# A change to a kernel

A Trainium2 kernel in raw Bass. Each change is traced through the code before it is run; then its result is given, and at the end why.

## The inputs

From the reference program:

~~~python
D_MODEL = 2048
BATCH = 1
SEQ = 512
DEPTH = 2
N_MEM = 256
Q_BLOCK = 128
RMS_EPS = 1e-6
NEG_INF = -1e30
MAX_POS_OFFSET = 1024
S5_WIDTH = 1024
S5_GROUP = 16
S5_GROUPS = S5_WIDTH // S5_GROUP
S5_STATE = 64
S5_DT_MIN = 1e-3
S5_DT_MAX = 1e-1
FOX_HEADS = 8
FOX_HEAD_DIM = 128
FOX_WIDTH = FOX_HEADS * FOX_HEAD_DIM
FOX_FORGET_BIAS = 2.0
MEM_HEADS = 4
MEM_HEAD_DIM = 128
MEM_WIDTH = MEM_HEADS * MEM_HEAD_DIM
MLA_HEADS = 8
MLA_Q_RANK = 512
MLA_KV_RANK = 512
MLA_NOPE = 128
MLA_ROPE = 64
MLA_V = 128
MLA_WIDTH = MLA_HEADS * MLA_V
ROPE_THETA = 10000.0
NSA_HEADS = 8
NSA_KV_GROUPS = 2
NSA_HEAD_DIM = 128
NSA_WIDTH = NSA_HEADS * NSA_HEAD_DIM
NSA_KV = NSA_KV_GROUPS * NSA_HEAD_DIM
NSA_CMP_LEN = 32
NSA_CMP_STRIDE = 16
NSA_CMP_HIDDEN = 256
NSA_SLC_BLOCK = 64
NSA_SLC_TOPK = 16
NSA_WINDOW = 512
FORCE_SCORE = 1e6
T5_BUCKETS = 32
T5_MAX_DIST = 1024
N_EVEN = (DEPTH + 1) // 2
N_ODD = DEPTH // 2
EVEN_IN = sum(EVEN_SPLITS)
ODD_IN = sum(ODD_SPLITS)
~~~

The reference program's inputs, by name, type and shape:

~~~text
x: float32 [1, 512, 2048]
mem: float32 [1, 256, 2048]
positions: int32 [1, 512]
norm_g: float32 [2, 2048]
mem_norm_g: float32 [2048]
final_norm_g: float32 [2048]
t5_table: float32 [32, 8]
w_out: float32 [2, 2560, 2048]
mem_w_kv: float32 [2, 2048, 1024]
even_w_in: float32 [1, 2048, 7176]
s5_lam_re: float32 [1, 64, 64]
s5_lam_im: float32 [1, 64, 64]
s5_log_dt: float32 [1, 64]
s5_b_re: float32 [1, 64, 64, 16]
s5_b_im: float32 [1, 64, 64, 16]
s5_c_re: float32 [1, 64, 16, 64]
s5_c_im: float32 [1, 64, 16, 64]
s5_d: float32 [1, 64, 16]
s5_w_glu: float32 [1, 1024, 1024]
fox_b_f: float32 [1, 8]
odd_w_in: float32 [1, 2048, 6744]
mla_g_cq: float32 [1, 512]
mla_g_ckv: float32 [1, 512]
mla_w_uq: float32 [1, 512, 1536]
mla_w_ukv: float32 [1, 512, 2048]
nsa_cmp_pe: float32 [1, 2, 32, 128]
nsa_cmp_w1: float32 [1, 2, 4096, 256]
nsa_cmp_w2: float32 [1, 2, 256, 128]
~~~

## The kernel

This version passes the check below. Parts that the changes do not touch are left out, as marked.

~~~python
import numpy as np
import math
from contextlib import ExitStack
import concourse.bass as bass
from concourse import mybir
F32 = mybir.dt.float32
F32R = mybir.dt.float32r
I32 = mybir.dt.int32
BF16 = mybir.dt.bfloat16
ACT = mybir.ActivationFunctionType
ALU = mybir.AluOpType
AX = mybir.AxisListType.X
ds = bass.ds
P = 128
D = 2048
T = 512
# ... lines 17 to 19 left out
TT = T // P
# ... lines 21 to 27 left out
RAW = 4
COLS = 512
# ... lines 30 to 41 left out
def build(nc, a):
    x, mem = a["x"][0], a["mem"][0]
    out = a["out"][0]
    with ExitStack() as ctx:
        def sb(name, shape, dt=F32):
            return ctx.enter_context(nc.sbuf_tensor(name, shape, dt))
        def sem(name):
            return ctx.enter_context(nc.semaphore(name))
        def dram(name, shape, dt=F32):
            return nc.dram_tensor(name, shape, dt, kind="Internal").ap()
        yE = dram("yE", (EVEN_IN, T))
        yO = dram("yO", (ODD_IN, T))
        uD = dram("uD", (T, 1024))
        vE = dram("vE", (T, 1024))
        vO = dram("vO", (T, 512))
        hA = [dram(f"hA{l}", (T, D)) for l in range(2)]
        kmD = [dram(f"kmD{l}", (512, NMEM)) for l in range(2)]
        vmD = [dram(f"vmD{l}", (NMEM, 512)) for l in range(2)]
        wraw = sb("wraw", [P, RAW, 2, COLS])
        wsp = sb("wsp", [P, RAW, 2, 2, COLS], F32R)
        A = sb("A", [P, 40, T], F32R)
        stage = sb("stage", [P, 4, COLS])
        S = sb("S", [P, 16384])
        ident = sb("ident", [P, P])
# ... lines 66 to 69 left out
        PS = ctx.enter_context(nc.psum_tensor("PS", [P, 8, 512], F32))
        w_loaded = [sem(f"w_loaded{i}") for i in range(RAW)]
# ... lines 72 to 96 left out
        def job(name, w, k_tiles, chunks, cols=COLS, nf=4, mode="F", n=T, hi=0, lo=16, to_stage=True, parts=None, turned=(), spc=None):
            spc = spc or k_tiles // 2
            j = dict(name=name, w=w.rearrange("(k p) n -> p k n", p=P), spc=spc, chunks=chunks, cols=cols,
                     nf=nf, mode=mode, n=n, hi=hi, turned=turned, lo=lo, stage=to_stage, parts=parts or [(0, chunks, 0)],
                     first_free=list(last_free), **{k + "0": v for k, v in count.items()})
            last = chunks - 1 if to_stage else chunks - 1 - (chunks - 1) % 2
            for f in range(nf):
                last_free[f] = count["bank"] + nf * last + f + 1
            count["slot"] += spc * chunks
            count["bank"] += nf * chunks
            count["done"] += (nf - 1) * chunks
            if to_stage:
                count["stored"] += chunks
            plan.append(j)
            return j
        for l in range(2):
            job(f"memk{l}", mwk[l][:, 0:512], KD, 1, mode="F", n=NMEM)
            job(f"memv{l}", mwk[l][:, 512:1024], KD, 1, mode="T", nf=2)
        w_even = a["even_w_in"][0]
        E0 = job("E0", w_even, KD, 2, mode="T")
        E1 = job("E1", w_even, KD, 12, parts=[(0, 8, 1024), (8, 12, 1032)], turned=(6, 7))
        banks_of_e1 = list(last_free)
        E2 = job("E2", w_even[:, 5120:5128], KD, 1, cols=8, nf=1, spc=1)
        last_free[:] = banks_of_e1
        GLU = job("GLU", a["s5_w_glu"][0], 8, 2, hi=32, lo=8, to_stage=False)
        OUT0A = job("OUT0A", a["w_out"][0][0:1024, :], 8, 4, mode="T", hi=0, lo=KM)
        OUT0B = job("OUT0B", a["w_out"][0][1024:MIX, :], KM - 8, 4, mode="T", hi=8, lo=KM + 8, to_stage=False)
        w_odd = a["odd_w_in"][0]
# ... lines 125 to 131 stand in the diff
        def gate_raw(q):
            return wraw[:, q, 0, 0:8 * KD].rearrange("p (k c) -> p k c", c=8)
        def gate_split(q, part):
            return wsp[:, q, 0, 0, 0:16 * KD].rearrange("p (k c) -> p k c", c=16)[:, :, 8 * part:8 * part + 8]
        def sp_slot(sp, j, c, s, n, q, rounds, early, part0):
# ... lines 137 to 142 stand in the diff
            if j is O2:
                sp.dma_start(wraw[:, q, :, 0:64], j["w"][:, 2 * s:2 * s + 2, 1024:1088]).then_inc(w_loaded[q], 16)
                sp.dma_start(wraw[:, q, :, 64:88], j["w"][:, 2 * s:2 * s + 2, 4672:4696]).then_inc(w_loaded[q], 16)
                return
            if j is O1 and isinstance(c, int) and c in (5, 6):
                for half in range(2):
                    sp.dma_start(wraw[:, q, :, 256 * half:256 * half + 256],
                                 j["w"][:, 2 * s:2 * s + 2, ds(3648 + 512 * half + 256 * (c - 5), 256)]).then_inc(w_loaded[q], 16)
                return
            sp.dma_start(wraw[:, q, :, 0:j["cols"]],
                         j["w"][:, 2 * s:2 * s + 2, ds(col, j["cols"])]).then_inc(w_loaded[q], 16)
        def act_slot(act, j, n, q, rounds, early):
# ... lines 155 to 160 stand in the diff
            act.wait_ge(w_loaded[q], rounds * 16 + 16 * (1 + halves))
            if not early:
                act.wait_ge(slot_used, n - 3)
            if j is E2:
                nc.scalar.activation(gate_split(q, 0), gate_raw(q), ACT.Copy).then_inc(w_hi, 1)
                return
            nc.scalar.activation(wsp[:, q, 0, :, 0:j["cols"]], wraw[:, q, :, 0:j["cols"]], ACT.Copy).then_inc(w_hi, 1)
        def dve_slot(dve, j, n, q):
            dve.wait_ge(w_hi, n + 1)
            if j is E2:
                nc.vector.tensor_tensor(gate_split(q, 1), gate_raw(q), gate_split(q, 0).bitcast(F32), ALU.subtract).then_inc(w_lo, 1)
                return
            nc.vector.tensor_tensor(wsp[:, q, 1, :, 0:j["cols"]], wraw[:, q, :, 0:j["cols"]],
                                    wsp[:, q, 0, :, 0:j["cols"]].bitcast(F32), ALU.subtract).then_inc(w_lo, 1)
        def pe_part(pe, j, c, s, n, q, free, bank, m0, m1):
            turned = j["mode"] == "T" or (isinstance(c, int) and c in j["turned"])
            nf = j["nf"]
            for m in range(m0, m1):
                kk, f, i = m // (3 * nf), m // 3 % nf, m % 3
                if s == j["spc"] - 1:
                    kk, f = m // 3 % 2, m // 6
                kt = 2 * s + kk
                wp, ap = ((0, j["hi"]), (0, j["lo"]), (1, j["hi"]))[i]
                if m == 0:
                    pe.wait_ge(w_lo, n + 1)
                if j is OUT0A and c == 0:
                    pass
                elif kk == 0 and s == 0 and i == 0 and free[f] is not None:
                    pe.wait_ge(banks_free, free[f])
                if j["name"][:3] == "mem":
                    tile, o = (24 if ap == j["lo"] else 32) + kt // 2, kt % 2 * NMEM
                else:
                    tile, o = ap + kt, 0
                if turned:
                    lhs = A[:, tile, o + f * P:o + f * P + P]
                    rhs = wsp[:, q, wp, kk, :]
                    dst = PS[:, bank + f, :]
                else:
                    lhs = wsp[:, q, wp, kk, f * P:f * P + min(P, j["cols"])]
                    rhs = A[:, tile, o:o + j["n"]]
                    dst = PS[0:min(P, j["cols"]), bank + f, 0:j["n"]]
                mm = nc.tensor.matmul(dst, lhs, rhs, start=(s == 0 and kk == 0 and i == 0),
                                      stop=(s == j["spc"] - 1 and kk == 1 and i == 2))
                if s == j["spc"] - 1 and kk == 1 and i == 2 and f < nf - 1:
# ... lines 205 to 209 left out
        def chunk_slots(j, c):
            for s in range(j["spc"]):
                base = j["slot0"] + s
                if isinstance(c, int):
                    n = base + c * j["spc"]
                    yield s, n, n % RAW, n // RAW, n < RAW
                else:
                    assert j["spc"] % RAW == 0
                    yield s, c * j["spc"] + base, base % RAW, c * (j["spc"] // RAW) + base // RAW, False
        def sp_chunk(sp, j, c, part0=None):
            for s, n, q, r, early in chunk_slots(j, c):
                sp_slot(sp, j, c, s, n, q, r, early, part0)
        def pe_free(j, c):
# ... lines 223 to 229 left out
            if j is GLU and c == 1:
                free[0] = E2["bank0"] + 1
            return free, second
        def pe_rows_last(pe, j, c, held):
            slots = list(chunk_slots(j, c))
            for s, n, q, r, early in slots[:-held]:
                pe_slot(pe, j, c, s, n, q, pe_free(j, c)[0], 4)
            for f in range(4):
                for s, n, q, r, early in slots[-held:]:
                    if f == 0:
                        pe.wait_ge(w_lo, n + 1)
                    for m in range(6):
                        kk, i = m // 3, m % 3
                        wp, ap = ((0, j["hi"]), (0, j["lo"]), (1, j["hi"]))[i]
                        mm = nc.tensor.matmul(PS[:, 4 + f, :], A[:, ap + 2 * s + kk, f * P:f * P + P], wsp[:, q, wp, kk, :], start=False,
                                              stop=(s == j["spc"] - 1 and m == 5))
# ... lines 246 to 256 left out
        def pe_forget_gates(pe):
            n = E2["slot0"]
# ... lines 259 to 261 left out
            order = list(range(8, KD)) + list(range(8))
            for kt in order:
                first, last = kt == order[0], kt == order[-1]
                for low in ((False, True) if first else (True, False)):
                    rows, ap = (8, E2["lo"]) if low else (16, E2["hi"])
                    mm = nc.tensor.matmul(PS[0:rows, 4, :], both[:, kt, 0:rows], A[:, ap + kt, :], start=(first and not low),
# ... lines 268 to 271 left out
        yF = dram("yF", (2, 8, T))
# ... lines 273 to 278 left out
        def act_evac(act, j, c, func=ACT.Copy, scale=1.0):
            if not (isinstance(c, int) and c * 1 + j["stored0"] == 0):
                act.wait_ge(stored, c * 16 + j["stored0"] * 16)
            for f in range(j["nf"]):
                if f < j["nf"] - 1:
                    act.wait_ge(bank_done, c * (j["nf"] - 1) + (j["done0"] + f + 1))
                else:
                    act.wait_ge(slot_used, c * j["spc"] + (j["slot0"] + j["spc"]))
                n = j["n"] if j["mode"] == "F" else COLS
                rows, bank = (16, 4) if j is E2 else (min(P, j["cols"]), f)
                nc.scalar.activation(stage[0:rows, f, 0:n], PS[0:rows, bank, 0:n], func, scale=scale).then_inc(banks_free, 1)
            act_store(act, j, c)
        def act_chunk(act, j, c, pending, hook=None, split=0):
            for s, n, q, r, early in chunk_slots(j, c):
                if s == min(3, j["spc"] - 1):
                    pending()
                if s >= split:
                    act_slot(act, j, n, q, r, early)
                if hook:
# ... lines 298 to 303 stand in the diff
            name = j["name"]
            rows = lambda v: v.rearrange("(f p) t -> p f t", p=P)
            if name[:3] == "mem":
                return rows((kmD if name[3] == "k" else vmD)[int(name[4])])
            if name == "E0":
                return rows(uD[:, c * COLS:(c + 1) * COLS])
            if name == "E1":
                return rows(yE[ds(c * COLS + 1024, COLS), :])
            if name == "O1":
                return rows(yO[ds(c * COLS, COLS), :])
# ... lines 314 to 320 stand in the diff
            n = j["n"] if j["mode"] == "F" else COLS
            src = stage[:, 0:j["nf"], 0:n] if j["cols"] >= P else stage[0:16 if j is E2 else j["cols"], 0, 0:n]
            act.dma_start(store_rows(j, c), src).then_inc(stored, 16)
        hrows = S[:, 0:8192].rearrange("p (t d) -> p t d", t=4)
        junk = PS[:, 4:8, :]
# ... lines 326 to 342 left out
        def act_square_part(act, v, c):
            for t in range(4):
# ... lines 345 to 347 left out
                nc.scalar.activation(s_tile(14336 + 512 * t), hrows[:, t, c * COLS:(c + 1) * COLS], ACT.Square,
# ... lines 349 to 352 left out
        def act_tile(act, v, k):
# ... lines 354 to 356 left out
            nc.scalar.activation(normed(v, k, False), PS[:, 4 + k % 4, 0:v["tiles"] * P], ACT.Copy,
                                 scale=gcol[:, v["g"], k:k + 1]).then_inc(nt_hi, 1)
        PIECES = (slice(0, 512), slice(512, D))
        def act_scale(act, v, i, piece):
            act.wait_ge(rows_ok, ROWS0[v["k"]] + 1)
            cs = PIECES[piece]
            nc.scalar.activation((scaled if v["k"] == 2 else hrows)[:, i, cs], hrows[:, i, cs], ACT.Copy, scale=small[:, 20 + i:21 + i]).then_inc(rows_act, 1)
# ... lines 364 to 373 left out
        def first_slots(j):
            return list(chunk_slots(j, 0))
# ... lines 376 to 386 left out
        def act_row_root(act, v, t):
            act.wait_ge(banks_free, v["out"]["bank0"] + 13 + t)
            act.wait_ge(sq_done, v["sq0"] + 9 + t)
            nc.scalar.activation(s_tile(14336 + 512 * t), hrows[:, t, 3 * COLS:D], ACT.Square, accum_out=sqp[:, t, 3:4]).then_inc(sq_done, 1)
# ... lines 391 to 411 left out
        def act_part(act, t, c0, c1):
            o, i, r = scale_part(t, slice(c0, c1))
            nc.scalar.activation(o, i, ACT.Copy, scale=r).then_inc(rows_act, 1)
# ... lines 415 to 433 left out
        def dve_tile(dve, v, k):
            if k == 0 and v["k"] == 0:
                dve.wait_ge(gains_ok, 1)
            if k == 8 and v["k"] == 1:
                dve.wait_ge(slot_used, E0["slot0"])
# ... lines 439 to 441 left out
        def pe_tile(pe, v, k):
# ... lines 443 to 449 left out
            rows = scaled if v["k"] == 2 else hrows
            for t in range(v["tiles"]):
                mm = nc.tensor.transpose(PS[:, 4 + k % 4, t * P:(t + 1) * P], rows[:, t, k * P:(k + 1) * P], ident[:, :])
# ... lines 453 to 668 left out
        def act_prep(act, s):
            if s == 5:
                act.wait_ge(prepT, 1)
                nc.scalar.activation(prm, PS[:, 4, 0:256].rearrange("p (k j) -> p k j", k=8), ACT.Copy).then_inc(prepE, 1)
            if s == 7:
                act.wait_ge(prepT, 2)
                for i in range(2):
                    for h in range(2):
                        for e in range(2):
                            src = PS[e * 64:e * 64 + 64, 4 + 2 * i + h, :].rearrange("p (j k c) -> p j k c", j=16, k=2)[:, :, e, :]
                            nc.scalar.activation(ct[e * 64:e * 64 + 64, i, 16 * h:16 * h + 16, :], src, ACT.Copy).then_inc(prepE, 1)
# ... lines 680 to 698 left out
        def pool_powers(pool):
# ... lines 700 to 707 left out
            def tt(o, i, j_, op=ALU.mult):
                k[0] += 1
                nc.gpsimd.tensor_tensor(o, i, j_, op).then_inc(cprime, 1)
# ... lines 711 to 880 left out
        def act_u(act, m):
            act.wait_ge(u_in, 16 * (m + 1))
            act.wait_ge(*((set_pe, 3 * m - 1) if m else (cprime, 7)))
            nc.scalar.activation(Ug.rearrange("p g (s c) -> p s g c", s=8), Un.rearrange("p s (g c) -> p s g c", g=8), ACT.Copy).then_inc(set_ev, 1)
        def act_set(act, m):
# ... lines 886 to 888 left out
            for i in range(2):
                nc.scalar.activation(WT[:, i], PS[:, 4 + i, :].rearrange("p (j q) -> p j q", j=4), ACT.Copy).then_inc(set_ev, 1)
# ... lines 891 to 893 left out
            nc.scalar.activation(US, PS[:, 6, :].rearrange("p (g n) -> p g n", g=8), ACT.Copy).then_inc(set_ev, 1)
# ... lines 895 to 900 left out
        def act_x(act, m):
# ... lines 902 to 904 left out
            for e in range(2):
                q = slice(e * 64, e * 64 + 64)
                src = PS[q, 4:6, :].rearrange("p i (j e n) -> p i j e n", j=4, e=2)[:, :, :, e, :]
                nc.scalar.activation(BU[q, :, :, :], src, ACT.Copy).then_inc(x_ev, 1)
# ... lines 909 to 924 left out
        def act_y(act, m, half):
# ... lines 926 to 928 left out
            nc.scalar.activation(Yn.rearrange("p t (j e c) -> p j t e c", j=4, e=2)[:, :, :, half, :],
                                 PS[0:64, 6 + half, :].rearrange("p (j t c) -> p j t c", j=4, t=8), ACT.Copy).then_inc(yn_ev, 1)
# ... lines 931 to 937 left out
        def act_yt(act, m):
# ... lines 939 to 941 left out
            nc.scalar.activation(yT.rearrange("p (n t) -> p t n", t=8), PS[:, 4, :].rearrange("p (t n) -> p t n", t=8), ACT.Copy).then_inc(y_ev, 1)
# ... lines 943 to 997 left out
        def act_z(act, s):
# ... lines 999 to 1006 left out
            if s in (6, 7):
# ... lines 1008 to 1010 left out
                nc.scalar.activation(A[:, 32 + k:36 + k, :], zS[:, k:k + 4, :], ACT.Copy).then_inc(zhi_ok, 1)
# ... lines 1012 to 1020 left out
        def act_glu(act, c):
            for f in range(4):
                k = 4 * c + f
                act.wait_ge(*((bank_done, GLU["done0"] + 3 * c + f + 1) if f < 3 else (slot_used, GLU["slot0"] + 4 * (c + 1))))
# ... lines 1025 to 1047 left out
        def dve_forget(dve):
# ... lines 1049 to 1056 left out
            nc.vector.tensor_tensor_scan(mnS, one_sb[0:8, 0:1].broadcast_to([8, T]), mnS, 0.0, ALU.mult, ALU.add).then_inc(fch2, 1)
# ... lines 1058 to 1061 left out
        def dve_out_row(dve, j, c, h0, t):
            dve.wait_ge(*((bank_done, j["done0"] + 3 * c + t + 1) if t < 3 else (slot_used, j["slot0"] + j["spc"] * (c + 1))))
            if c == 0:
                dve.wait_ge(rows_in[t], h0 + 16)
            dst = hrows[:, t, c * COLS:(c + 1) * COLS]
            nc.vector.tensor_tensor(dst, PS[:, 4 * (c % 2) + t, :], dst, ALU.add).then_inc(banks_free, 1)
        def dve_out(dve, j, c, h0):
            for t in range(4):
                dve_out_row(dve, j, c, h0, t)
# ... lines 1071 to 1078 left out
        a_sc, a_mx, a_ex, a_rc, a_nr, a_tr, a_ev, a_pv = [sem(f"att_{n}") for n in (
            "scores", "max", "exp", "reciprocal", "normed", "turned", "turned_out", "values")]
        a_fin0, a_fin1, a_fin = [sem(f"att_{n}") for n in ("gated", "head_high", "head_low")]
        a_ld, a_vld, a_gl = [[sem(f"att_{n}{r}") for r in range(2)] for n in ("qk_in", "v_in", "gate_in")]
        class Att:
            def __init__(self, name, upp, units, tile0, n_heads, base, n_in, in_off, vt, scale):
                self.name, self.upp, self.units, self.tile0, self.heads = name, upp, units, tile0, n_heads
                self.pairs = n_heads // 2
                self.uph = upp // 2
                self.scale = scale
                self.vt = vt
                self.inp = [[s_tile(in_off + 512 * (n_in * r + i)) for i in range(n_in)] for r in range(2)]
                o = base
                nv = max(1, len(vt))
                self.v = [s_tile(o + 512 * nv * r, nv).rearrange("p (s j d) -> p s j d", s=nv, j=4) for r in range(2)]
                o += 1024 * nv
                self.p = [s_tile(o + 512 * r) for r in range(4)]
                o += 2048
                self.pt = [s_tile(o + 512 * r) for r in range(2)]
                o += 1024
                self.tmp = [s_tile(o + 512 * r) for r in range(2)]
                self.end = o + 1024
                self.b0 = HEADS0 // 2
# ... lines 1102 to 1111 stand in the diff
        def known_negative(b, k, c):
            return isinstance(b, int) and b * k + c <= 0
        def wait(eng, s_, b, k, c):
            if not known_negative(b, k, c):
                eng.wait_ge(s_, b * k + c)
        SB = (0, 1, 4, 5)
        TB = (2, 6)
        OB = (3, 7)
        def unit(t, x):
            return t.units[x % t.uph]
        def pe_scores(pe, t, b, x):
            u = unit(t, x)
            r = (x // t.uph) % 2
            bank = PS[:, SB[x % 4], :]
            if x % t.uph == 0:
                pe.wait_ge(t.ld[r], b * t.ld_inc + (t.ld_inc * (1 - t.b0) + t.ld0))
            wait(pe, t.ex, b, t.upp, x - 3)
            u["score"](pe, bank, r, b, x)
        def dve_max(dve, t, b, x):
# ... lines 1131 to 1133 left out
            dve.wait_ge(t.sc, num(b, t.upp, x + 1))
            wait(dve, t.ex, b, t.upp, x - 3)
            top = stats[:, 4 + c:5 + c]
            if u["bias"]:
                nc.vector.tensor_tensor_reduce(bank, bank, u["bias"]((x // t.uph) % 2)[:, 0:w], -1.0, 3e38, ALU.add, ALU.min,
# ... lines 1139 to 1141 left out
        def act_exp(act, t, b, x):
            u = unit(t, x)
            w, c = u["w"], x % 4
            act.wait_ge(t.mx, num(b, t.upp, x + 1))
            wait(act, t.tr, b, t.upp, x - 3)
            wait(act, t.nr, b, t.upp, x - 3)
            nc.scalar.activation(t.p[x % 4][:, 0:w], PS[:, SB[x % 4], 0:w], ACT.Exp, bias=stats[:, 4 + c:5 + c],
                                 scale=-1.0 if u["bias"] else 1.0, accum_out=stats[:, 8 + c:9 + c]).then_inc(t.ex, 1)
        def dve_recip(dve, t, b, x):
            c = x % 4
            dve.wait_ge(t.ex, num(b, t.upp, x + 1))
            wait(dve, t.nr, b, t.upp, x - 3)
            nc.vector.reciprocal(stats[:, 12 + c:13 + c], stats[:, 8 + c:9 + c]).then_inc(t.rc, 1)
        def dve_norm_p(dve, t, b, x):
            u = unit(t, x)
            w, c = u["w"], x % 4
            dve.wait_ge(t.rc, num(b, t.upp, x + 1))
# ... lines 1159 to 1163 left out
        def pe_turn(pe, t, b, x):
            u = unit(t, x)
            pe.wait_ge(t.nr, num(b, t.upp, x + 1))
            wait(pe, t.ev, b, t.upp, x - 1)
            for j_ in range(u["nb"]):
                mm = nc.tensor.transpose(PS[:, TB[x % 2], j_ * P:j_ * P + P], t.p[x % 4][:, j_ * P:j_ * P + P], ident[:, :])
            mm.then_inc(t.tr, 1)
        def act_turned(act, t, b, x):
            u = unit(t, x)
            n = u["nb"] * P
            act.wait_ge(t.tr, num(b, t.upp, x + 1))
            wait(act, t.pv, b, t.upp, x - 1)
            nc.scalar.activation(t.pt[x % 2][:, 0:n], PS[:, TB[x % 2], 0:n], ACT.Copy).then_inc(t.ev, 1)
        def pe_values(pe, t, b, x):
            u = unit(t, x)
# ... lines 1179 to 1186 stand in the diff
            for j_ in range(u["nb"]):
# ... lines 1188 to 1215 stand in the diff
            dve.wait_ge(t.pv, num(b, t.upp, t.uph * (h + 1)))
            wait(dve, t.fin, b, 2, h + 1)
            dve.wait_ge(t.gl[r], b * 16 + (16 + 16 * (h // 2) + t.gl0))
            nc.vector.tensor_tensor(t.tmp[r], PS[:, OB[r], :], t.inp[r][-1], ALU.mult).then_inc(t.fin0, 1)
            dve.wait_ge(t.fin0, num(b, 2, h + 1))
            nc.vector.tensor_copy(A[:, ds(tile, 1), :], t.tmp[r].unsqueeze(1)).then_inc(t.fin1, 1)
            dve.wait_ge(t.fin1, num(b, 2, h + 1))
            nc.vector.tensor_tensor(A[:, ds(tile + KM, 1), :], t.tmp[r].unsqueeze(1), A[:, ds(tile, 1), :].bitcast(F32),
                                    ALU.subtract).then_inc(t.fin, 1)
        LT, LV = 3, 4
        def run_pairs(eng, t, body, unrolled=False):
            body(t.b0, range(0, t.upp))
            if unrolled:
                for b in range(t.b0 + 1, t.b0 + t.pairs):
                    body(b, range(0, t.upp))
            else:
                with eng.Fori(t.b0 + 1, t.b0 + t.pairs) as b:
                    body(b, range(0, t.upp))
            body(t.b0 + t.pairs, range(0, LV + 1), tail=True)
        def pe_att(pe, t):
            def body(b, xs, tail=False):
                first = isinstance(b, int) and b == t.b0
# ... lines 1238 to 1244 stand in the diff
                        pe_values(pe, t, b, x - LV)
            run_pairs(pe, t, body)
        def dve_att_start(dve):
            for c in (0, 4):
                nc.vector.memset(stats[:, c:c + 1], 0.0).then_inc(a_fin, 1)
            dve.wait_ge(a_fin, 2)
        def dve_att(dve, t):
            def body(b, xs, tail=False):
                first = isinstance(b, int) and b == t.b0
                for x in xs:
                    last = (x >= 1 or not first) and not (tail and x >= 1)
                    if (x - LV) % t.uph == 0 and ((x - LV) // t.uph > 0 or not first):
                        dve_finish(dve, t, b, (x - LV) // t.uph - 1)
                    if not tail:
# ... lines 1259 to 1262 left out
                        dve_norm_p(dve, t, b, x - 1)
                    if first and 1 <= x < 5:
                        seq_split(dve, lambda e, n, q, r: dve_slot(e, OUT1A, n, q), SEQ1, (x - 1,))
            run_pairs(dve, t, body)
        def act_att(act, t):
# ... lines 1268 to 1275 stand in the diff
                        act_exp(act, t, b, x)
                    if first and 1 <= x < 5:
                        seq_split(act, lambda e, n, q, r: act_slot(e, OUT1A, n, q, r, False), SEQ1, (x - 1,))
            run_pairs(act, t, body)
        def pool_mla(pool, t):
            def gate(r, head, row):
# ... lines 1282 to 1302 stand in the diff
        ORDER = (3, 0, 2, 1)
        def blocks(score, v, bias=None, gate=None, full=None):
            return [dict(i=i, w=full or (i + 1) * P, nb=(full or (i + 1) * P) // P, score=score(i), v=v, bias=bias, gate=gate,
                         first=True, last=True) for i in ORDER]
        INV_SQ = 128.0 ** -0.5
        cumS = S[0:8, 15872:16384]
        cumD = dram("cumD", (8, T))
# ... lines 1310 to 1312 left out
        class Seq:
            def __init__(self, l, units, fill, resid, gap):
                self.l, self.units, self.fill, self.resid = l, units, fill, resid
                self.u0, self.h0 = ((0, 0), (UNITS0 + 32, HEADS0 + 8))[l]
# ... lines 1317 to 1321 left out
                self.steps = len(units) + LV
                span = self.steps / 4
                self.cut, self.pe_end, self.chunk_end = [], {}, []
                done = 0
                for x in range(self.steps):
# ... lines 1327 to 1344 left out
                assert at < self.steps
        def seq_fill(pe, t, m0, m1):
            j = t.fill
            while m0 < m1:
                slot = m0 // 24
                c, s = slot // j["spc"], slot % j["spc"]
                n = j["slot0"] + slot
# ... lines 1352 to 1354 left out
                if c == 0 and t.l == 1 and m0 % 24 == 0:
                    pe.wait_ge(MLA.fin, MLA.done - 6 + 2 * s)
                pe_part(pe, j, c, s, n, n % RAW, pe_free(j, c)[0], 0, m0 - 24 * slot, m2 - 24 * slot)
                m0 = m2
        def seq_split(eng, slot_fn, t, slots):
            j = t.fill
            for slot in slots:
                n = j["slot0"] + slot
                slot_fn(eng, n, n % RAW, n // RAW)
        def pe_chunk_of_heads(pe, j, fin0):
            pe.wait_ge(a_fin, fin0 + 2)
            pe_chunk(pe, j, 0, lambda s: pe.wait_ge(a_fin, fin0 + 2 * s + 4) if s < 5 else None)
        def pe_seq(pe, t):
            for x in range(t.steps):
# ... lines 1369 to 1386 left out
        def seq_turn(pe, t, x):
# ... lines 1388 to 1390 left out
            for j_ in range(u["nb"]):
                mm = nc.tensor.transpose(PS[:, 6, j_ * P:j_ * P + P], seqP[x % 4][:, j_ * P:j_ * P + P], ident[:, :])
            mm.then_inc(a_tr, 1)
        def seq_values(pe, t, x):
            u, U = t.units[x], t.u0 + x
            if u["k"] == 0:
                pe.wait_ge(a_vld[u["r"]], t.vld0 + u["vld"])
                pe.wait_ge(a_fin0, t.h0 + u["H"])
            pe.wait_ge(a_ev, U + 1)
            i = u["i"]
            for j_ in range(u["nb"]):
                mm = nc.tensor.matmul(PS[:, 7, i * P:i * P + P], u["v"](j_), seqT[x % 2][:, j_ * P:j_ * P + P],
                                      start=(j_ == 0 and u["first"]), stop=(j_ == u["nb"] - 1 and u["last"]))
            mm.then_inc(a_pv, 1)
        def act_seq(act, t):
            seq_resid_load(act, t, 0)
            for x in range(t.steps):
# ... lines 1408 to 1413 left out
            for x in range(t.steps, t.steps + 6):
# ... lines 1415 to 1422 left out
        def seq_resid_load(act, t, c):
            act.wait_ge(stored, 16 * (t.fill["stored0"] + c))
            act.dma_start(stage[:, :, :], t.resid[:, c * COLS:(c + 1) * COLS].rearrange("(f p) d -> p f d", p=P)).then_inc(resid_in, 16)
        def seq_turned(act, t, x):
# ... lines 1427 to 1431 left out
            nc.scalar.activation(seqT[x % 2][:, 0:n], PS[:, 6, 0:n], ACT.Copy).then_inc(a_ev, 1)
        def seq_exp(act, t, x):
# ... lines 1434 to 1438 left out
            nc.scalar.activation(seqP[c][:, 0:w], PS[:, 4 + x % 2, 0:w], ACT.Exp, bias=stats[:, 4 + c:5 + c],
                                 scale=-1.0 if u["bias"] is not None else 1.0, accum_out=stats[:, 8 + c:9 + c]).then_inc(a_ex, 1)
        def dve_seq(dve, t):
            j = t.fill
            for x in range(t.steps + 3):
                if x - LV in t.end:
                    seq_finish(dve, t, t.end.index(x - LV))
# ... lines 1446 to 1454 left out
        def seq_add(dve, t, c, f):
# ... lines 1456 to 1460 left out
            else:
                dve.wait_ge(slot_used, j["slot0"] + 4 * (c + 1))
            nc.vector.tensor_tensor(stage[:, f, :], PS[:, f, :], stage[:, f, :], ALU.add).then_inc(banks_free, 1)
        def seq_max(dve, t, x):
# ... lines 1465 to 1470 left out
            if u["bias"] is not None:
# ... lines 1472 to 1474 left out
        def seq_norm(dve, t, x):
# ... lines 1476 to 1483 left out
            if u["gate"] is not None:
# ... lines 1485 to 1487 left out
        def seq_finish(dve, t, H):
            G, r = t.h0 + H, H % 2
# ... lines 1490 to 1498 left out
        def pool_seq(pool, t, early=0):
            def qk(H):
                if H >= 2:
                    pool.wait_ge(a_sc, t.u0 + t.end[H - 2])
                    if t.units[t.start[H - 2]]["bias"] is not None:
# ... lines 1504 to 1509 left out
            def gate(H):
                if H >= 2:
                    pool.wait_ge(a_fin0, t.h0 + H - 1)
# ... lines 1513 to 1540 left out
        def fox_head(h):
# ... lines 1542 to 1549 left out
            def load_qk(pool, s_):
                qk = S[:, 8192 + 1536 * r:9216 + 1536 * r].rearrange("p (s t) -> p s t", s=2)
                pool.dma_start(qk, yE[2048:4096, :].rearrange("(s r) t -> r s t", s=2)[h * P:(h + 1) * P, :, :]).then_inc(s_, 16)
                pool.dma_start(cumB[r], cumD[h:h + 1, :].broadcast_to([P, T])).then_inc(s_, 16)
            def load_v(pool, s_):
                pool.dma_start(seqV[r][:, 0, :, :], vE[:, h * P:(h + 1) * P].rearrange("(j p) d -> p j d", p=P)).then_inc(s_, 16)
            return head_units(h, [dict(i=i, w=(i + 1) * P, nb=i + 1, score=score(i), v=lambda j_: seqV[r][:, 0, j_, :], bias=cumB[r][:, 0:(i + 1) * P],
                                       gate=None, first=True, last=True) for i in ORDER], ld=32 * (h // 2 + 1), vld=16 * (h // 2 + 1), vn=1,
                              out_gate=g, gate_rows=yE[5120 + h * P:5248 + h * P, :], load_qk=load_qk, load_v=load_v)
        def mem_head(l, h, y, q_row, g_row, ld0, vld0):
# ... lines 1560 to 1567 left out
            def load_qk(pool, s_):
                pool.dma_start(q, y[q_row + h * P:q_row + h * P + P, :]).then_inc(s_, 16)
                pool.dma_start(k, kmD[l][h * P:(h + 1) * P, :]).then_inc(s_, 16)
            def load_v(pool, s_):
                pool.dma_start(v, vmD[l][:, h * P:(h + 1) * P].rearrange("(j p) d -> p j d", p=P)).then_inc(s_, 16)
            return head_units(H, [dict(i=i, w=NMEM, nb=2, score=score(i), v=lambda j_: v[:, j_, :], bias=None, gate=None, first=True, last=True)
                                  for i in ORDER], ld=ld0 + 32 * (h // 2 + 1), vld=vld0 + 16 * (h // 2 + 1), vn=1,
                              out_gate=g, gate_rows=y[g_row + h * P:g_row + h * P + P, :], load_qk=load_qk, load_v=load_v)
        SEQ0 = Seq(0, [u for h in range(8) for u in fox_head(h)] + [u for h in range(4) for u in mem_head(0, h, yE, 6144, 6656, 128, 64)], OUT0A, x, 1)
# ... lines 1577 to 1583 stand in the diff
        pec = sb("pec", [P, 2, 32])
        cols = sb("cols", [P, 16])
        ones = sb("ones", [P, P])
        const_in, const_ok = sem("const_in"), sem("const_ok")
        OFF = [0, 160, 448, 864]
# ... lines 1589 to 1612 left out
        def pool_t5_loads(pool):
# ... lines 1614 to 1616 left out
            pool.dma_start(poskI, a["positions"].broadcast_to([P, T])).then_inc(t5_in, 16)
# ... lines 1618 to 1630 left out
            nc.gpsimd.tensor_copy(identB, ident[:, :]).then_inc(const_ok, 1)
# ... lines 1632 to 1651 left out
        def dve_t5_ind(dve, n):
# ... lines 1653 to 1657 left out
            for j_ in range(4):
                nc.vector.tensor_scalar(indS[n % 4][j_][:, 0:w], poskS[:, 0:w], atS[:, 4 * n + j_:4 * n + j_ + 1], None,
                                        ALU.is_le).then_inc(t5_ind, 1)
        def pe_t5(pe, n0):
            for n in (n0, n0 + 1):
# ... lines 1663 to 1667 left out
                for i in range(3):
                    for j_ in range(4):
                        nc.tensor.matmul(bank[32 * j_:32 * j_ + 32, 0:w], dB[i], indS[n % 4][j_][:, 0:w], start=(i == 0), stop=False)
                for j_ in range(4):
                    rows = slice(32 * j_, 32 * j_ + 32)
                    mm = nc.tensor.matmul(bank[rows, w - P:w], identB[:, rows], mixB[:, 112 - 16 * g:240 - 16 * g], start=False, stop=True)
                mm.then_inc(t5_pe, 1)
        def act_t5_row(act, n):
# ... lines 1676 to 1680 left out
            nc.scalar.activation(rowS[n % 2][:, 0:w], bank[:, 0:w], ACT.Copy).then_inc(t5_row, 1)
            nc.scalar.activation(rowS[n % 2][:, w:w + w // 16 - 1], bank[:, 31:w:16], ACT.Copy).then_inc(t5_row, 1)
# ... lines 1683 to 1730 left out
        def dve_x(dve):
            dve.wait_ge(cmp_in, 32)
            for k in range(2):
                raw, pe_ = rawS[k], pec[:, k, :]
                rv = bass.AP(tensor=raw.tensor, offset=raw.offset, ap=[raw.ap[0], [512, 2], [16, 31], [1, 32]])
                pv = bass.AP(tensor=pe_.tensor, offset=pe_.offset, ap=[pe_.ap[0], [0, 2], [0, 31], [1, 32]])
                nc.vector.tensor_tensor(XS[k][:, :, 0:31, :], rv, pv, ALU.add).then_inc(x_ok, 1)
# ... lines 1738 to 1760 left out
        def dve_cn_low(dve, i):
            dve.wait_ge(slot_used, O2["slot0"] + 5 + i)
# ... lines 1763 to 1803 left out
        def dve_late(dve, c, s):
            if (c, s) == (6, 6):
                dve_x(dve)
            if (c, s) == (6, 7):
                dve.wait_ge(x_ok, 4)
                nc.vector.tensor_tensor(twoS, ident[:, 0:64], ident[:, 64:128], ALU.add).then_inc(two_ok, 1)
# ... lines 1810 to 1850 left out
        def act_w1_out(act, k):
            act.wait_ge(w1_used, 4 * k + 4)
            act.wait_ge(x_ok, 4)
            nc.scalar.activation(hidS[:, k, :], PS[:, 4 + 2 * k, 0:256], ACT.Copy).then_inc(w1_out, 1)
# ... lines 1855 to 1865 left out
        def mla_score(i):
            def score(pe, bank, r, b, x):
                w = (i + 1) * P
                q, k = MLA.inp[r][0], MLA.inp[r][1]
                nc.tensor.matmul(bank[:, 0:w], q[:, i * P:i * P + P], k[:, 0:w], start=True, stop=False)
                if x % 4 == 0:
                    pe.wait_ge(rope_ok, num(b, 2, x // 4 + 3 - 2 * MLA.b0))
                half = slice(64 * r, 64 * r + 64)
# ... lines 1874 to 1880 stand in the diff
        qa, qb = s_tile(11776), s_tile(12800)
        angS, turnS = s_tile(13824), s_tile(14336)
        posrS, posrI = s_tile(14848), s_tile(15360).bitcast(I32)
        sinR, cosR = turnS, posrS
        rope_ok, rope_in, rope_t, rope_tab, kr_in = sem("rope_ok"), sem("rope_in"), sem("rope_t"), sem("rope_tab"), sem("kr_in")
        rope_ld, rope_c = sem("rope_ld"), sem("rope_c")
        def pool_rotary(pool, src, s_):
            for e in range(2):
                pool.dma_start(qa[64 * e:64 * e + 64, :], src(e, 0, 64)).then_inc(s_, 16)
                pool.dma_start(qb[64 * e:64 * e + 32, :], src(e, 32, 32)).then_inc(s_, 16)
                pool.dma_start(qb[64 * e + 32:64 * e + 64, :], src(e, 0, 32)).then_inc(s_, 16)
        def pool_rope_start(pool):
            pool.wait_ge(cn_ok, 8)
            pool.dma_start(posrI, a["positions"].broadcast_to([P, T])).then_inc(rope_in, 16)
# ... lines 1895 to 1925 left out
        def pool_rotary_load(pool, h):
            pool.wait_ge(rope_ok, 2 if isinstance(h, int) else h + 2)
            pool_rotary(pool, lambda e, o, n: quD[ds(h * 192 + (192 * e + P + o), n), :], rope_ld)
        def pool_rotary_turn(pool, h):
            static = isinstance(h, int)
# ... lines 1931 to 1942 stand in the diff
        a_tiles = lambda k, n: A[:, k:k + n, :].rearrange("p k t -> p (k t)").bitcast(F32)
        nsaQ, nsaKs, nsaKw = [[a_tiles(16 + i, 1), S[:, 8192 + 512 * i:8704 + 512 * i]] for i in range(3)]
        nsaB = [a_tiles(36, 3)[:, 0:LB], S[:, 13312:13312 + LB]]
        nsaKc = [a_tiles(39, 1)[:, 0:NPAD], S[:, 15104:15104 + NPAD]]
        nsaVc = [a_tiles(39, 1)[:, 128:256], S[:, 15136:15264]]
        nsaG = [S[:, 7680:8192], S[:, 9728:10240]]
        def nsa_head(h):
# ... lines 1950 to 1955 left out
            def load_qk(pool, s_):
                pool.dma_start(nsaQ[r], yO[1024 + h * P:1152 + h * P, :]).then_inc(s_, 16)
                for k in range(2):
                    pool.dma_start((nsaKs, nsaKw)[k][r], yO[2560 + 256 * k + grp * P:2688 + 256 * k + grp * P, :]).then_inc(s_, 16)
                pool.dma_start(nsaB[r], biasD[:, h, :]).then_inc(s_, 16)
                if h == 0:
                    pool.wait_ge(cmp_out, 32)
                pool.dma_start(nsaKc[r], cmpD[grp, :, 0:NPAD]).then_inc(s_, 16)
            def load_v(pool, s_):
                pool.dma_start(nsaVc[r], cmpD[grp, :, NPAD:]).then_inc(s_, 16)
                for k in range(2):
                    pool.dma_start(seqV[r][:, k, :, :], vO[:, 256 * k + grp * P:256 * k + grp * P + P].rearrange("(j p) d -> p j d", p=P)).then_inc(s_, 16)
            units = []
            for i in ORDER:
                w = (i + 1) * P
                for which in (0, 1, 2):
# ... lines 1972 to 1974 left out
                    units.append(dict(i=i, w=n, nb=1 if which == 2 else i + 1, score=score(i, which, n),
                                      v=(lambda j_, k=which: seqV[r][:, k, j_, :] if k < 2 else nsaVc[r]), bias=nsaB[r][:, o:o + n],
# ... lines 1977 to 1980 left out
        def pe_nsa_gates(pe):
            pe.wait_ge(glog_in, 16)
            for i in range(4):
                mm = nc.tensor.transpose(PS[:, 6, i * 24:i * 24 + 24], gateL[:, i * P:i * P + P], ident[0:24, 0:24])
# ... lines 1985 to 1991 left out
        def dve_gain(dve, c):
            if c == 0:
                dve.wait_ge(gf_in, 16)
            for t in range(4):
                dve.wait_ge(sq_done, NORMS[3]["sq0"] + 4 * c + t + 1)
                part = hrows[:, t, c * COLS:(c + 1) * COLS]
                nc.vector.tensor_tensor(part, part, gfS[:, c * COLS:(c + 1) * COLS], ALU.mult).then_inc(hg_ok, 1)
        HALF = slice(0, D // 2)
        def dve_last_row(dve, t):
# ... lines 2001 to 2004 left out
            third, last = slice(D // 2, 3 * COLS), slice(3 * COLS, D)
            nc.vector.scalar_tensor_tensor(hrows[:, t, last], hrows[:, t, last], r, gfS[:, last], ALU.mult, ALU.mult).then_inc(fin_ok, 1)
            nc.vector.tensor_scalar(hrows[:, t, third], hrows[:, t, third], r, None, ALU.mult).then_inc(fin_ok, 1)
        def act_last_row(act, t):
            act_row_root(act, NORMS[3], t)
            act.wait_ge(hg_ok, 12)
            nc.scalar.activation(hrows[:, t, HALF], hrows[:, t, HALF], ACT.Copy, scale=small[:, 20 + t:21 + t]).then_inc(fin_act, 1)
            act.wait_ge(fin_act, t + 1)
            act.dma_start(out[t * P:(t + 1) * P, HALF], hrows[:, t, HALF]).then_inc(out_sem, 16)
        def sp_out(sp):
            rest = slice(D // 2, D)
            for t in range(TT):
                sp.wait_ge(fin_ok, 2 * t + 2)
                sp.dma_start(out[t * P:(t + 1) * P, rest], hrows[:, t, rest]).then_inc(out_sem, 16)
            sp.wait_ge(out_sem, 128)
        block = ctx.enter_context(nc.Block())
        @block.sync
        def _(sp):
            for t in range(2):
                sp.dma_start(hrows[:, t, :], mem[t * P:(t + 1) * P, :]).then_inc(mem_in[t], 16)
            for j in plan:
                for c0, c1, _ in j["parts"]:
                    if j["spc"] % RAW == 0 and c1 - c0 > 2:
                        sp_chunk(sp, j, c0)
                        with sp.Fori(c0 + 1, c1) as c:
                            sp_chunk(sp, j, c, c0)
                    else:
                        for c in range(c0, c1):
                            sp_chunk(sp, j, c)
            sp_out(sp)
        @block.gpsimd
        def _(pool):
# ... lines 2037 to 2041 left out
            nc.gpsimd.memset(ident[:, :], 0.0).then_inc(ident_ok, 1)
# ... lines 2043 to 2045 left out
            nc.gpsimd.affine_select(out=ident[:, :], in_=ident[:, :], compare_op=ALU.not_equal, fill=1.0, base=0,
# ... lines 2047 to 2108 left out
            pool.wait_ge(stored, 16 * (UKV["stored0"] + 1))
# ... lines 2110 to 2117 left out
            pool.wait_ge(slot_used, OUT1A["slot0"])
            pool_seq(pool, SEQ1, 1)
            pool.wait_ge(MLA.fin, MLA.done)
            pool_seq(pool, SEQ1, 2)
            pool.wait_ge(a_fin, MLA.done + HEADS0)
# ... lines 2123 to 2206 left out
        def _(pe):
            pe.wait_ge(ident_ok, 6)
            pe.wait_ge(gains_in, 48)
            nc.tensor.transpose(PS[:, 0, 0:3 * KD], gnat, ident[0:3 * KD, 0:3 * KD]).then_inc(gains_pe, 1)
# ... lines 2211 to 2249 left out
            pe.wait_ge(MLA.fin0, 2 * MLA.b0 + 8)
# ... lines 2251 to 2256 left out
        def _(dve):
            dve.wait_ge(ident_ok, 6)
            nc.vector.tensor_copy(identR[:, :], ident[:, :]).then_inc(mask_ok, 1)
# ... lines 2260 to 2362 left out
~~~

## The check

Each version is built for the chip and then run in the instruction-level simulator with its race detector on. The run must end, and the outputs must be finite and agree with the reference within bounds. A version can fail by a data race, a semaphore race, a deadlock, NaN or inf, wrong values, a read of memory that it has not written, or a refusal by the build. The simulator fills memory that was never written with NaN and refuses most reads of bytes that still belong to an earlier tile.

## Change 1, to the kernel above

~~~diff
--- before.py
+++ after.py
@@ -125,7 +125,7 @@
         O1 = job("O1", w_odd, KD, 13, turned=(6,), parts=[(0, 2, 0), (2, 5, 1088), (5, 7, 1088), (7, 8, 2136), (8, 10, -3008), (10, 12, -424), (12, 13, 88)])
         O2 = job("O2", w_odd, KD, 1, cols=88, nf=1)
         UQ = job("UQ", a["mla_w_uq"][0], 4, 3, hi=32, lo=8)
-        UKV = job("UKV", a["mla_w_ukv"][0], 4, 4, hi=36, lo=12)
+        UKV = job("UKV", a["mla_w_ukv"][0], 4, 4, hi=36, lo=12, turned=(1, 3))
         OUT1A = job("OUT1A", a["w_out"][1][0:1024, :], 8, 4, mode="T", hi=0, lo=KM)
         OUT1B = job("OUT1B", a["w_out"][1][1024:MIX, :], KM - 8, 4, mode="T", hi=8, lo=KM + 8, to_stage=False)
         jobs = {j["name"]: j for j in plan}
@@ -137,6 +137,12 @@
             if not early:
                 sp.wait_ge(w_lo, n - 3)
             col = c * COLS + [sh for c0, c1, sh in j["parts"] if c0 <= (part0 if part0 is not None else c) < c1][0]
+            if j is UKV:
+                heads = j["w"].rearrange("p k (h e d) -> p k h e d", e=2, d=P)
+                for kk in range(2):
+                    sp.dma_start(wraw[:, q, kk, :].rearrange("p (h d) -> p h d", d=P),
+                                 heads[:, 2 * s + kk, 4 * (c // 2):4 * (c // 2) + 4, c % 2, :]).then_inc(w_loaded[q], 16)
+                return
             if j is E2:
                 sp.dma_start(gate_raw(q), j["w"]).then_inc(w_loaded[q], 16)
                 return
@@ -155,6 +161,7 @@
             halves = 0
             if isinstance(n, int):
                 pairs = list(range(O1["slot0"] + 5 * O1["spc"], O1["slot0"] + 7 * O1["spc"])) + list(range(O2["slot0"], O2["slot0"] + O2["spc"]))
+                pairs += list(range(UKV["slot0"], UKV["slot0"] + 4 * UKV["spc"]))
                 halves = len([m for m in pairs if m <= n and m % RAW == n % RAW])
             elif j is O1:
                 halves = 2 * O1["spc"] // RAW
@@ -298,6 +305,8 @@
                     hook(s)
         def store_rows(j, c):
             if c in j["turned"] if isinstance(c, int) else False:
+                if j is UKV:
+                    return vM[:, c // 2 * COLS:(c // 2 + 1) * COLS].rearrange("(f p) d -> p f d", p=P)
                 return (vE[:, (c - 6) * COLS:(c - 5) * COLS] if j is E1 else vO).rearrange("(f p) d -> p f d", p=P)
             if j["name"] in ("OUT0A", "OUT1A"):
                 return hA[j is OUT1A][:, c * COLS:(c + 1) * COLS].rearrange("(f p) d -> p f d", p=P)
@@ -314,7 +323,7 @@
             if name == "UQ":
                 return rows(quD[c * COLS:(c + 1) * COLS, :])
             if name == "UKV":
-                return rows(kvD[c * COLS:(c + 1) * COLS, :])
+                return rows(kvD[c // 2 * COLS:(c // 2 + 1) * COLS, :])
             return {"E2": yF.rearrange("g r t -> (g r) t"), "O2": yO[6656:6744, :]}[name]
         def act_store(act, j, c):
             act.wait_ge(banks_free, c * j["nf"] + (j["bank0"] + j["nf"]))
@@ -1102,10 +1111,8 @@
                 self.tile0 -= 2 * self.b0
                 self.sc, self.mx, self.ex, self.rc, self.nr, self.tr, self.ev, self.pv = a_sc, a_mx, a_ex, a_rc, a_nr, a_tr, a_ev, a_pv
                 self.fin0, self.fin1, self.fin = a_fin0, a_fin1, a_fin
-                self.vtp, self.vte = sem("v_turned"), sem("v_out")
                 self.ld, self.gl = a_ld, a_gl
                 self.ld0, self.gl0 = 16 * HEADS0, 0
-                self.v0 = -2 * self.b0
                 self.done = 2 * self.b0 + n_heads + 2
         def num(b, k, c):
             return b * k + c
@@ -1179,8 +1186,7 @@
             r = (x // t.uph) % 2
             h0 = x // t.uph
             if x % t.uph == 0:
-                if t.vt:
-                    pe.wait_ge(t.vte, num(b, 2, h0 + 1 + t.v0))
+                pe.wait_ge(v_in[r], num(b, 16, 16 - 16 * t.b0))
                 wait(pe, t.fin0, b, 2, h0 - 1)
             pe.wait_ge(t.ev, num(b, t.upp, x + 1))
             i = u["i"]
@@ -1188,28 +1194,6 @@
                 mm = nc.tensor.matmul(PS[:, OB[r], i * P:i * P + P], u["v"](r, j_), t.pt[x % 2][:, j_ * P:j_ * P + P],
                                       start=(j_ == 0 and u["first"]), stop=(j_ == u["nb"] - 1 and u["last"]))
             mm.then_inc(t.pv, 1)
-        def vt_at(t, x):
-            steps = {0: (), 1: (2,), 2: (0, 2)}[len(t.vt)]
-            return (x // t.uph, steps.index(x % t.uph)) if x % t.uph in steps else None
-        def pe_vt(pe, t, b, x):
-            if vt_at(t, x) is None:
-                return
-            h, k = vt_at(t, x)
-            r = h % 2
-            if k == 0:
-                wait(pe, t.fin0, b, 2, h - 1)
-            else:
-                pe.wait_ge(t.vte, num(b, 2, h + k + t.v0))
-            for j_ in range(4):
-                mm = nc.tensor.transpose(PS[:, OB[r], j_ * P:j_ * P + P], t.inp[r][t.vt[k]][:, j_ * P:j_ * P + P], ident[:, :])
-            mm.then_inc(t.vtp, 1)
-        def act_vt(act, t, b, x):
-            if vt_at(t, x) is None:
-                return
-            h, k = vt_at(t, x)
-            r = h % 2
-            act.wait_ge(t.vtp, num(b, 2, h + k + 1 + t.v0))
-            nc.scalar.activation(t.v[r][:, k, :, :], PS[:, OB[r], :].rearrange("p (j d) -> p j d", j=4), ACT.Copy).then_inc(t.vte, 1)
         def dve_finish(dve, t, b, h):
             r = h % 2
             tile = num(b, 2, t.tile0 + h)
@@ -1238,7 +1222,6 @@
                 for x in xs:
                     if not tail:
                         pe_scores(pe, t, b, x)
-                        pe_vt(pe, t, b, x)
                     if (x >= LT or not first) and not (tail and x >= LT):
                         pe_turn(pe, t, b, x - LT)
                     if (x >= LV or not first) and not (tail and x >= LV):
@@ -1268,8 +1251,6 @@
             def body(b, xs, tail=False):
                 first = isinstance(b, int) and b == t.b0
                 for x in xs:
-                    if not tail:
-                        act_vt(act, t, b, x)
                     if (x >= LT or not first) and not (tail and x >= LT):
                         act_turned(act, t, b, x - LT)
                     if not tail:
@@ -1282,21 +1263,25 @@
                 wait(pool, t.fin0, *head)
                 pool.dma_start(t.inp[r][-1], yO[ds(num(*row) * P + 4096, P), :]).then_inc(t.gl[r], 16)
             gate(0, (t.b0, 2, -1), (t.b0, 2, -2 * t.b0))
+            mla_v(pool, 0, 0)
+            mla_v(pool, 1, 1)
             pool_sum(pool, qrS, 1)
             with pool.Fori(t.b0 + 1, t.b0 + t.pairs) as b:
                 h = num(b, 2, -2 * t.b0)
                 pool_rotary_load(pool, h)
                 gate(1, (b, 2, -2), (b, 2, -1 - 2 * t.b0))
                 wait(pool, t.sc, b, t.upp, -t.uph)
-                wait(pool, t.vtp, b, 2, t.v0 - 1)
                 mla_qkv(pool, h, 0, t.ld[0])
                 pool_rotary_turn(pool, h)
                 pool_sum(pool, qrS, 0)
                 wait(pool, t.sc, b, t.upp, 0)
-                wait(pool, t.vtp, b, 2, t.v0)
                 mla_qkv(pool, num(b, 2, 1 - 2 * t.b0), 1, t.ld[1])
+                wait(pool, t.pv, b, t.upp, -t.uph)
+                mla_v(pool, h, 0)
                 pool_sum(pool, qrS, 1)
                 gate(0, (b, 2, -1), (b, 2, -2 * t.b0))
+                wait(pool, t.pv, b, t.upp, 0)
+                mla_v(pool, num(b, 2, 1 - 2 * t.b0), 1)
             gate(1, (t.b0 + t.pairs, 2, -2), (t.b0 + t.pairs, 2, -1 - 2 * t.b0))
         def causal_mask(bank, w):
             return nc.tensor.matmul(bank[:, w - P:w], identR[:, :], masknegR[:, :], start=False, stop=True)
@@ -1577,7 +1562,8 @@
         h1D = dram("h1D", (T, D))
         biasD = dram("biasD", (P, 8, LB))
         quD = dram("quD", (1536, T))
-        kvD = dram("kvD", (2048, T))
+        kvD = dram("kvD", (1024, T))
+        vM = dram("vM", (T, 1024))
         cmpD = dram("cmpD", (2, P, NPAD + P))
         h1_out = sem("h1_out")
         thr = sb("thr", [P, 1])
@@ -1874,7 +1860,8 @@
                 nc.tensor.matmul(bank[:, 0:w], qrS[half, i * P:i * P + P], krS[half, 0:w], start=False, stop=False)
                 causal_mask(bank, w).then_inc(MLA.sc, 1)
             return score
-        MLA = Att("mla", 8, blocks(mla_score, lambda r, j_: MLA.v[r][:, 0, j_, :]), 0, 8, 0, 4, 5120, (2,), 192.0 ** -0.5)
+        MLA = Att("mla", 8, blocks(mla_score, lambda r, j_: MLA.v[r][:, 0, j_, :]), 0, 8, 0, 4, 5120, (), 192.0 ** -0.5)
+        v_in = [sem(f"mla_v_in{r}") for r in range(2)]
         MLA.ld_inc = 32
         qrS, krS = s_tile(10240), s_tile(11264)
         MLA.inp[0] = [s_tile(10752), s_tile(12288), s_tile(13312), s_tile(9216)]
@@ -1931,12 +1918,10 @@
             pool.wait_ge(rope_ld, 96 if static else h * 48 + 96)
             pool_turn(pool, 1 if static else h // 2 + 1)
         def mla_qkv(pool, h, r, s_):
-            if r == 0:
-                kv = S[:, 12288:14336].rearrange("p (s e t) -> p s e t", s=2, e=2)[:, :, 0, :]
-            else:
-                kv = S[:, 7680:8704].rearrange("p (s t) -> p s t", s=2)
             pool.dma_start(MLA.inp[r][0], quD[ds(h * 192, P), :]).then_inc(s_, 16)
-            pool.dma_start(kv, kvD[ds(h * 256, 2 * P), :].rearrange("(s p) t -> p s t", s=2)).then_inc(s_, 16)
+            pool.dma_start(MLA.inp[r][1], kvD[ds(h * P, P), :]).then_inc(s_, 16)
+        def mla_v(pool, h, r):
+            pool.dma_start(MLA.v[r][:, 0, :, :], vM[:, ds(h * P, P)].rearrange("(j p) d -> p j d", p=P)).then_inc(v_in[r], 16)
         gtmS = sb("gtm", [P, 4, 24])
         gateL = S[0:24, 15360:15872]
         glog_in, glog_pe, glog_ok, p_zero = sem("glog_in"), sem("glog_pe"), sem("glog_ok"), sem("p_zero")
~~~

### Trace

1. The diff, in order.
   - UKV job: `turned=(1, 3)`; chunks 1 and 3 swap stationary and moving operands.
   - `sp_slot`: UKV slots load by two DMAs into `wraw[:, q, kk, :]`, each +16 on `w_loaded[q]`.
   - `act_slot`: eight UKV slots (4 × spc 2) join `pairs`.
   - `store_rows`: odd UKV chunks go to `vM`, even ones to `kvD` at `c // 2`.
   - `Att`: `vtp`, `vte` and `v0` go.
   - `pe_values`: the `vte` wait becomes `pe.wait_ge(v_in[r], num(b, 16, 16 - 16 * t.b0))`.
   - `vt_at`, `pe_vt`, `act_vt` and their calls go (banks `OB[r]`, tiles `t.v[r]`).
   - `pool_mla`: `mla_v` added twice before the loop and twice inside it, with `t.pv` waits; the `t.vtp` waits go.
   - `kvD` becomes (1024, T); `vM` (T, 1024) is new.
   - MLA: `vt` becomes `()`; two `v_in` semaphores are created.
   - `mla_qkv` loads one K tile; `mla_v` loads V into `MLA.v[r]`.

2. Weight loading. `w` is [P, 4, 2048]; split as (h e d) with e=2, d=128 it gives h=8. Chunk c takes heads 4*(c//2) to +4, half c%2, so each DMA moves [128, 4, 128] into 512 columns. The shapes agree. Does the count on `w_loaded[q]` agree? Each UKV slot adds 32 instead of 16, and `halves` counts each earlier or equal pair slot on the same q once. UKV has spc 2, and `chunk_slots` asserts `spc % RAW == 0` for a symbolic c, so UKV is static and takes the `isinstance(n, int)` branch. OUT1A's slots reach `act_slot` through `seq_split` with integers and pick up the larger count. The count holds.

3. Turned chunks. For c=1, `lhs = A[:, tile, f*P:...]`, `rhs = wsp[:, q, wp, kk, :]`, `dst = PS[:, f, :]`: rows are tokens, columns are four heads' V. `act_evac` copies [128, 512] per bank. Chunk 1 lands in vM columns 0–511 and chunk 3 in 512–1023. Chunks 0 and 2 land in kvD rows 0–511 and 512–1023, and `kvD[ds(h * P, P), :]` finds head h at 128h. The values agree.

4. Is V of heads 0 and 1 stored before `mla_v(pool, 0, 0)`? It is now in chunk 1, while the printed Pool wait is `stored >= 16 * (UKV["stored0"] + 1)`, chunk 0 only. Lines 2110 to 2117 after it, where `pool_mla` must be called, are left out. The unchanged loop reads later chunks with no `stored` wait of its own, so a fuller wait there is plausible, but it cannot be seen. This remains open.

5. Tiles. With base 0 and `nv = max(1, len(vt))`, `nv` is 1 for `(2,)` and for `()`, so `v` stays at S 0–1023 and nothing moves. K goes to `inp[0][1]` = 12288 and `inp[1][1]` = 7680, the same starts as the old `kv` view. The new DMA writes S 0–1023, where ACT used to write; who last used those columns is not fully printed.

6. Removed waits. `wait(pool, t.vtp, ...)` protected `inp[r][2]`, which nothing loads now; K is still protected by the `t.sc` waits. PE's `fin0` wait for bank `OB[r]` stays in `pe_values`. ACT's wait and write of `v` are replaced by the DMA and `v_in`.

7. Reuse of `v[r]`. In trip b, `wait(pool, t.pv, b, t.upp, -t.uph)` is pv >= 8b-4, the end of the previous pair's head 0; the second is pv >= 8b, the end of its head 1. Both are exactly the last readers of the slot overwritten. That leaves the question whether PE can always supply those counts.

8. The `v_in` wait by hand. `pe_att` calls `pe_values(pe, t, b, x - LV)` with LV = 4 and x in 0..7, so in a steady body the argument runs -4..3. Heads start at -4 and 0.
   - First body, b=b0: calls start at x=4, argument 0, r=0. The wait is 16*b0 + 16 - 16*b0 = 16 on `v_in[0]`. `mla_v(pool, 0, 0)` supplies 16. Passes.
   - Body b=b0+1, x=0: argument -4, so `x // 4` = -1, r = 1, `h0` = -1. This is head 1 of pair b0. The wait on `v_in[1]` is 16*(b0+1) + 16 - 16*b0 = 32.

   The old wait used `h0 + 1 + t.v0` and so shifted back for a negative head; the new constant does not depend on `h0`.

9. Who brings `v_in[1]` to 32? `mla_v(pool, 1, 1)` before the loop gives 16. The next increment is the last line of Pool's trip b=b0+1, after `wait(pool, t.pv, b, t.upp, 0)`, that is pv >= 8*b0+8. At this point PE has issued values for four units of pair b0, so pv reaches only 8*b0+4. The four missing increments are the matmuls of head 1, arguments -4 to -1, all behind the wait for 32 on PE's in-order stream. PE waits for Pool's DMA and Pool waits for PE's values: a cycle with no third party that can raise either semaphore.

10. Could another instruction raise them? `v_in` is created in this diff and incremented only in `mla_v`. `a_pv` is also incremented by `seq_values`, but SEQ1's values follow MLA on PE, and MLA cannot finish. `known_negative` only skips integer b with a non-positive total, and `pe.wait_ge` does not go through it. The cycle stands.

11. The remaining trips would fare no better. The tail body, b=b0+4, would want 16*4+16 = 80 on `v_in[1]`, while four `mla_v` calls for r=1 give only 64. Head 0's wait, 16*(b-b0)+16, is met in every trip because its pv condition, 8b-4, was satisfied in the previous body.

12. Weighing. The hang at PE's second MLA body is certain on every schedule. The open points, the hidden `stored` wait and the earlier users of S 0–1023, could be met earlier as a race, but no printed line shows either fault. The forecast is that the run stops with PE waiting on `v_in[1]` and Pool waiting on `a_pv`.

Verdict before the run: it deadlocks (chance of passing: 3 in 100).

### Result

The version deadlocked.

~~~text
DeadlockException: Deadlock detected!
simulate(): machine quiescent with 5 timeline(s) still parked — deadlock:
  Core 0: PL waits for PE, PE waits for PL.
  The program has branches, so an instruction said to be still to come may never run.
  Core 0: PL is stuck at I-1807 (RegisterAlu, just before kernel.py:1924): att_values (Sem176) is 52 and must be >= 56. PE I-15148 (Matmult, kernel.py:1194) would add 1, but comes 5 instructions after I-15142, where PE is stuck; 123 more instructions would add to it.
  Core 0: PE is stuck at I-15142 (RegisterAlu, just before kernel.py:1194): mla_v_in1 (Sem221) is 16 and must be >= 32. PL I-1808 (DMACopy, kernel.py:1924) would add 16, but comes 1 instruction after I-1807, where PL is stuck.
  Core 0: SP is stuck at I-21107 (FusedRegOps, just before kernel.py:158): w_lo (Sem105) is 323 and must be >= 324. DVE I-19856 (TensorTensor, kernel.py:180) would add 1, but comes 76 instructions after I-19717, where DVE is stuck; 35 more instructions would add to it.
  Core 0: ACT is stuck at I-4329 (EventSemaphore, just before kernel.py:1183): att_turned (Sem174) is 54 and must be >= 55. PE I-15135 (Matmult, kernel.py:1176) adds 1 on each pass of its loop, and PE is stuck in that loop at I-15142; 122 more instructions would add to it.
  Core 0: DVE is stuck at I-19717 (RegisterAlu, just before kernel.py:1148): att_scores (Sem169) is 57 and must be >= 58. PE I-15128 (Matmult, kernel.py:1287) adds 1 on each pass of its loop, and PE is stuck in that loop at I-15142; 119 more instructions would add to it.
~~~

## Trying a fix

Step 9 found this cycle: PE needs `mla_v_in1` 32 but has 16, and PL needs `att_values` 56 but has 52. The constant in `pe_values` lost the head's shift. Body b with `h0` = -1 needs 16*(b-b0), so `h0 // 2` must enter; Pool's counts are right.

~~~diff
--- before.py
+++ after.py
@@ -1187,5 +1187,5 @@
             h0 = x // t.uph
             if x % t.uph == 0:
-                pe.wait_ge(v_in[r], num(b, 16, 16 - 16 * t.b0))
+                pe.wait_ge(v_in[r], num(b, 16, 16 * (1 + h0 // 2 - t.b0)))
                 wait(pe, t.fin0, b, 2, h0 - 1)
             pe.wait_ge(t.ev, num(b, t.upp, x + 1))
~~~

Head 1 now waits for 16, 32, 48 and 64 on `v_in[1]`, the tail body included, and head 0 keeps its counts. Each later load follows a `t.pv` count that comes after PE's wait, so no uncounted increment races. The risk is a fault that the hang hid: heads 4 to 7 read chunk 3 of `vM`, whose `stored` wait is likely in a left-out line. That weighs little. Chance of passing: 88 in 100.

The patched version passed the check.

The run confirms that the `h0 // 2` term cures the hang; the patched version was not run on a chip. It adds no order beyond the load that each head reads, and gives up neither an overlap nor a part of the change. The forecast's `stored` wait was a guess at left-out lines; the pass shows only that the simulator found no fault in the reads of `vM`. The printed lines show no second place to mend.

## Why change 1 failed

The rule comes from the code: a wait on a slot must ask for the load that its own head reads. Where the body runs `LV` units behind, its opening head belongs to the previous pair, so the threshold must move back by one load of that slot.

Before the change `pe.wait_ge(t.vte, num(b, 2, h0 + 1 + t.v0))` protected these lines, since its threshold carried `h0`. A chip would hang too (not run): the Trainium skill's page on debugging hangs names unsatisfiable semaphore waits as a cause.

The trace in hindsight. The forecast was right, and by the true cause. Steps 8 and 9 decided it, and both hold. Step 11's 80 against 64 recounts (one call before the loop and three inside it for `r` = 1), but the failing run did not get that far; the patched version asks for 64 there.

Steps 4 and 5 left two doubts on unprinted lines: the `stored` wait before the first `mla_v`, and the earlier users of S 0 to 1023. The patched version keeps both accesses, so the simulator finds no fault in either; for a chip that stays not run.

To carry over. When a wait is written or changed in a body that runs some units late across a loop edge, compute its threshold for the negative indices that belong to the previous trip, and compare it with what the producer can have added before it waits on that same consumer.
